# A change to a kernel

A Trainium2 kernel in raw Bass. Each change is traced through the code before it is run; then its result is given, and at the end why.

## The inputs

From the reference program:

~~~python
D_MODEL = 1024
BATCH = 1
SEQ = 256
DEPTH = 2
DEC_BATCH = 8
DEC_SEQ = 1
PAST_LEN = 2048
PAGE_SIZE = 128
GLA_HEADS = 4
GLA_DK = D_MODEL // 2 // GLA_HEADS
GLA_DV = D_MODEL // GLA_HEADS
GLA_RANK = 16
GLA_NORMALIZER = 16.0
GLA_CHUNK = 64
ATT_HEADS = 16
ATT_KV_HEADS = 4
ATT_DH = D_MODEL // ATT_HEADS
IDX_HEADS = 8
IDX_DH = 64
TOPK_MAX = 256
ATT_QBLK = 32
N_BUCKETS = 32
MAX_DISTANCE = 128
N_EXPERTS = 64
TOP_K = 8
N_GROUPS = 8
TOPK_GROUPS = 4
EXPERT_FF = 256
SHARED_FF = 256
ROUTE_SCALE = 2.5
MOE_BLK = 128
EPS = 1e-6
N_GLA_LAYERS = (DEPTH + 1) // 2
N_DSA_LAYERS = DEPTH // 2
kernel_name = 'gla_dsa_moe_hybrid_step'
~~~

The reference program's inputs, by name, type and shape:

~~~text
x_prompt: float32 [1, 256, 1024]
x_sample: float32 [8, 1, 1024]
c_prompt: float32 [1, 1024]
c_sample: float32 [8, 1024]
state_gla: float32 [1, 8, 4, 128, 256]
cache_k: float32 [1, 160, 128, 4, 64]
cache_v: float32 [1, 160, 128, 4, 64]
cache_idx_k: float32 [1, 160, 128, 64]
page_table: int32 [8, 16]
rel_bias: float32 [32, 16]
w_ada: float32 [2, 1024, 6144]
b_ada: float32 [2, 6144]
norm_mix: float32 [2, 1024]
norm_ffn: float32 [2, 1024]
norm_final: float32 [1024]
gla_w_in: float32 [1, 1024, 3088]
gla_w_g2: float32 [1, 16, 512]
gla_b_g2: float32 [1, 512]
gla_gnorm: float32 [1, 256]
gla_w_out: float32 [1, 1024, 1024]
dsa_w_in: float32 [1, 1024, 2120]
dsa_idx_ln_g: float32 [1, 64]
dsa_idx_ln_b: float32 [1, 64]
dsa_w_out: float32 [1, 1024, 1024]
moe_w_router: float32 [2, 1024, 64]
moe_router_bias: float32 [2, 64]
moe_w_gate: float32 [2, 64, 1024, 256]
moe_w_up: float32 [2, 64, 1024, 256]
moe_w_down: float32 [2, 64, 256, 1024]
shared_w_gate: float32 [2, 1024, 256]
shared_w_up: float32 [2, 1024, 256]
shared_w_down: float32 [2, 256, 1024]
~~~

## The kernel

This version passes the check below. Parts that the changes do not touch are left out, as marked.

~~~python
from contextlib import ExitStack
import math
import numpy as np
import concourse.bass as bass
from concourse import mybir
from concourse.bass import IndirectOffsetOnAxis, ds
F32 = mybir.dt.float32
BF16 = mybir.dt.bfloat16
I32 = mybir.dt.int32
U32 = mybir.dt.uint32
ALU = mybir.AluOpType
ACT = mybir.ActivationFunctionType
AX = mybir.AxisListType.X
P = 128
D = 1024
KT = D // P
SEQ, DEC = 256, 8
TOK = SEQ + DEC
TP = 3 * P
# ... lines 20 to 27 left out
AH, KVH, DH, IH, IDH = 16, 4, 64, 8, 64
# ... lines 29 to 38 left out
for _name, _w in (("ident", 128), ("tri", 128), ("gmask", 128), ("slot", 64), ("fold", 9), ("gtri", 64),
                  ("valid", 3), ("pcol", 1), ("jcol", 1), ("iota", NOV), ("scanm", 256),
                  ("m16", 128), ("rev", 128), ("expand", 128), ("cau", 128), ("row", 1), ("kvsel", 4), ("ones", 1), ("ones1024", 128),
                  ("blk64", 128), ("expt", 8), ("eps", 1)):
# ... lines 43 to 50 left out
def distance_onehot():
    c = np.zeros((32, 384), np.float32)
# ... lines 53 to 55 left out
def constants():
    c = {k: np.zeros((P, w), np.float32) for k, (_, w) in CONST.items()}
    p, f = np.arange(P)[:, None], np.arange(P)[None, :]
    c["ident"][:] = p == f
    c["tri"][:] = p < f
    c["gmask"][:] = (p // CH == f // CH) & (p <= f)
    c["slot"][:] = np.arange(CAP)[None, :] + 1
    c["fold"][:] = (p % 32) == np.arange(9)[None, :]
    g = np.arange(64)
    c["gtri"][:] = ((g % 8) < (g // 8))[None, :]
    c["valid"][:] = (np.arange(3)[None, :] * P + p) < TOK
    c["pcol"][:] = p
    c["jcol"][:] = (p >= CAP) + OOB
    c["iota"][:] = np.arange(NOV)[None, :]
    c["scanm"][:] = (np.arange(256) % CH != 0)[None, :]
    c["rev"][:] = p + f == P - 1
    c["m16"][:] = p // 16 == f // 16
    c["expand"][:8] = np.arange(128)[None, :] // 16 == np.arange(8)[:, None]
    c["expand"][32:40] = c["expand"][:8]
    c["kvsel"][:] = p % 32 // 4 == np.arange(4)[None, :]
    c["row"][:] = p % 8
    c["cau"][:] = np.where(f <= p, 0.0, NEG)
# ... lines 78 to 80 left out
    c["blk64"][:] = (p // 64 == f // 64) / 64
    c["expt"][:] = p // 16 == np.arange(8)[None, :]
    return np.concatenate([c[k] for k in CONST], axis=1)
DSAC = {}
_n = 0
for _name, _w in (("iota", 256), ("e8", 128), ("lb", 33), ("m0", 8), ("kslot", 2), ("left", 1), ("selfneg", 1), ("is15", 1),
                  ("par", 2), ("rbmask", 16), ("dist0", 1)):
    DSAC[_name] = (_n, _w)
    _n += _w
NDSAC = _n
DIGITS = [28 - 3 * i for i in range(10)] + [0]
NDSAI = 72
def dsa_constants():
    c = {k: np.zeros((P, w), np.float32) for k, (_, w) in DSAC.items()}
# ... lines 95 to 101 stand in the diff
    c["lb"][:, 32] = 1e6
    c["m0"][:] = (p % 32 < 16) & (2 * (p // 32) + p % 32 // 8 == np.arange(8)[None, :])
    c["kslot"][:] = p + P * np.arange(2)[None, :]
    c["left"][:] = PAST - PAGE * (p % 16)
    c["selfneg"][:] = np.where(p % 16 == 15, 0.0, -3e38)
    c["is15"][:] = p % 16 == 15
    c["par"][:] = np.where(p // 16 % 2 == np.arange(2)[None, :], 0.0, 1e6)
    c["rbmask"][:] = (p // 32 + 4 * (np.arange(16) // 8) == np.arange(16) % 8) * float(DH ** 0.5)
    c["dist0"][:] = p % 32 == 0
    return np.concatenate([c[k] for k in DSAC], axis=1)
def dsa_digits():
    row = np.zeros(NDSAI, np.int32)
    for i, shift in enumerate(DIGITS[:-1]):
        row[7 * i:7 * i + 7] = np.arange(1, 8) << shift
    row[70] = 1
    return np.broadcast_to(row, (P, NDSAI)).copy()
VROW = {"mix": 0, "ffn": 16, "final": 32, "gnorm": 40, "bg2": 42, "lng": 46, "lnb": 47}
def build(nc, ins, outs):
    ctx = ExitStack()
    with ctx:
# ... lines 122 to 124 left out
        def S(name):
            if name not in sems:
                sems[name] = ctx.enter_context(nc.semaphore(name))
            return sems[name]
# ... lines 129 to 140 left out
        def wait_alone(eng, name, value):
            eng.wait_ge(name, value)
            eng.sem_inc(S("passed"), 1)
        PS = ctx.enter_context(nc.psum_tensor("PS", [P, 8, 512], F32))
        cst = sb("cst", [P, NCONST])
        K = {k: cst[:, o:o + w] for k, (o, w) in CONST.items()}
        ring = sb("ring", [P, WS, 3, THIRD])
        xT = sb("xT", [P, KT, TOK])
        hT = sb("hT", [P, KT, TP])
# ... lines 150 to 164 left out
        def carver(width=AW):
            at = [0]
            def take(*shape, dt=F32):
                n = int(np.prod(shape))
# ... lines 169 to 183 left out
        dv = Chain(dve, "dve_chain")
# ... lines 185 to 210 left out
        def load_item(item, thirds):
            s, n = item
            if prior[item]:
                sp.wait_ge(S(f"slot_used{s}"), prior[item])
# ... lines 215 to 222 left out
        def cols(w, c0, n=256):
            return w[:, c0:c0 + n].rearrange("(k p) n -> p k n", p=P)
        def load_512(item, w, c0):
            s, n = item
            if prior[item]:
                sp.wait_ge(S(f"slot_used{s}"), prior[item])
            sp.dma_start(third(s, 0), cols(w, c0)).then_inc(S(f"slot_loaded{s}"), 16)
            for h in range(2):
                sp.dma_start(third(s, 1)[:, 4 * h:4 * h + 4, :], cols(w, c0 + 256)[:, 4 * h:4 * h + 4, :]).then_inc(S(f"slot_loaded{s}"), 16)
        def wide(s):
            return ring[:, s, :, :].rearrange("p t n -> p (t n)").rearrange("p (k n) -> p k n", k=KT)
        def load_wide(item, w, c0):
            s, n = item
            if prior[item]:
                sp.wait_ge(S(f"slot_used{s}"), prior[item])
            src = w[:, c0:c0 + 768].rearrange("(k p) n -> p k n", p=P)
# ... lines 239 to 249 left out
        after = [(it_sh[0][0] + i) % WS for i in range(1, WS)]
# ... lines 251 to 256 left out
        it_dsa = plan(3, at=[sa, sb_, sc_])
# ... lines 258 to 298 left out
        def pe_setup():
            pe.wait_ge(S("setup_in"), N_SETUP)
            pe.wait_ge(S("c_silu"), 1)
            for k in range(KT):
                m = pe.transpose(PS[:, 0, 16 * k:16 * k + 9], crow2[0:9, k * P:(k + 1) * P], K["ident"][0:9, 0:9])
            m = pe.transpose(PS[:, 1, 0:48], vrow[0:48, :], K["ident"][0:48, 0:48])
            pe.wait_ge(S("page_rep"), 1)
            pe.transpose(PS[:, 1, 160:168], ptx[0:DEC, :], K["ident"][0:DEC, 0:DEC])
# ... lines 307 to 343 left out
        def pe_ada_rows(l, i, b=0):
# ... lines 345 to 358 left out
            m.then_inc(S(f"slot_used{s}"), 1)
# ... lines 360 to 368 left out
        def pe_next_rows(i):
# ... lines 370 to 380 left out
            m.then_inc(S(f"slot_used{s}"), 1)
# ... lines 382 to 389 left out
        def act_next_rows(i):
            s, _ = it_ada[1][i]
            act.wait_ge(S(f"slot_used{s}"), prior[it_ada[1][i]] + 1)
# ... lines 393 to 406 left out
        def act_ada(l, items=range(8), b=0):
            if l and 0 in items:
                act.wait_ge(S("route_dve"), RD["mask"] + 1)
            for i in items:
                item = it_ada[l][i]
                n = 8 * l + i
                act.wait_ge(S(f"slot_used{item[0]}"), prior[item] + 1)
# ... lines 414 to 430 left out
        def pe_late_rows(i, b, b2=None):
# ... lines 432 to 441 left out
            if i < 7:
                pe.sem_inc(S(f"slot_used{s}"), 1)
# ... lines 444 to 448 left out
        def pe_late_fold(i, b, c0):
# ... lines 450 to 455 left out
            if i == 7:
                pe.wait_ge(S("mod_fold"), 16)
                pe.sem_inc(S(f"slot_used{s}"), 1)
# ... lines 459 to 546 left out
        def act_shift(n, l, part):
            shift = modT2[:, l, 24 * part:24 * part + 8, :]
            for k in range(KT):
                act.wait_ge(S("h_scaled"), KT * (n - 1) + k + 1)
                act.activation(hT[:, k, 0:SEQ], hT[:, k, 0:SEQ], ACT.Identity, bias=shift[:, k, 0:1]).then_inc(S("h_ready"), 1)
# ... lines 552 to 595 left out
        def pe_gla():
# ... lines 597 to 606 left out
            for m_ in range(24):
# ... lines 608 to 622 left out
                if m_ % 6 == 5:
                    pe.wait_ge(S("proj"), m_ + 1)
                    pe.sem_inc(S(f"slot_used{item[0]}"), 1)
# ... lines 626 to 738 left out
        def pe_sample_o(b):
            pe.wait_ge(S("sstate"), b + 1)
            for h in range(GH):
                m = pe.matmul(PS[32 * h:32 * h + DEC, 0, 0:GDV], qm[:, h, b, :], sbuf[b % NS][:, h, :], start=False, stop=(b == DEC - 1),
                              skip_group_check=True)
# ... lines 744 to 751 left out
        def pe_out_proj(items, src, n):
            for k in range(KT):
# ... lines 754 to 765 left out
                if k % 4 == 3:
                    pe.wait_ge(S("mix_out"), 8 * n + k + 1)
                    pe.sem_inc(S(f"slot_used{item[0]}"), 1)
            for k in range(KT - 2, KT):
                pe_norm_tile(2 * n + 1, k)
        def dve_out_proj(n):
# ... lines 772 to 775 left out
            for k in range(KT):
                dve.wait_ge(S("mix_out"), 8 * n + k + 1)
                add_gated(k, PS[:, 4 + k % 4, :], modT2[:, n], 16, tmp)
                dve.sem_inc(S("mix_added"), 1)
            dve.sem_inc(S("x_new"), 1)
        def dve_gla():
# ... lines 782 to 784 left out
            for m_ in range(16):
# ... lines 786 to 794 left out
                if m_ == 5:
# ... lines 796 to 800 left out
                    dve.tensor_tensor(d4, c4, c4[:, :, 31:32].broadcast_to([P, GH * 4, CH]), ALU.subtract).then_inc(S("gla_dve"), 1)
                if m_ == 9:
                    dve.wait_ge(S("exps"), 2)
                    dve.tensor_tensor(d4, c4, c4[:, :, 63:64].broadcast_to([P, GH * 4, CH]), ALU.subtract).then_inc(S("gla_dve"), 1)
# ... lines 805 to 1036 left out
        def sp_experts_first(l):
            for u in range(WS):
                s, n = it_ex[l][u]
                sp.wait_ge(S(f"slot_used{s}"), prior[it_ex[l][u]])
# ... lines 1041 to 1060 left out
        def pe_route(l):
# ... lines 1062 to 1153 left out
            pe.sem_inc(S(f"slot_used{s}"), 1)
# ... lines 1155 to 1213 left out
        def pe_add_pair(l, m, par, parts):
            if 0 in parts:
                pe.wait_ge(M(l, "oh"), m + 1)
# ... lines 1217 to 1224 left out
        def pe_body(l, i, n, h2, u, s, wsem, wval, over):
# ... lines 1226 to 1250 left out
            pe.transpose(PS[:, 5, 256:384], hm[b], K["ident"]).then_inc(M(l, "th"), 1)
# ... lines 1252 to 1257 left out
            pe.wait_ge(M(l, "hT"), n + 1)
# ... lines 1259 to 1326 left out
        def dve_route(l):
# ... lines 1328 to 1342 left out
            dve.sem_inc(S("route_dve"), 1)
# ... lines 1344 to 1417 left out
        def dve_list(l, i):
            dve.wait_ge(S("sel_used"), PER["sel_used"] * l + i + 1)
            g = slice(7 * i, 7 * i + 7)
            for b in range(2):
                q = slice(CAP * b, CAP * b + CAP)
# ... lines 1423 to 1431 left out
        def dve_rows(l, par, m, j):
            q = slice(512 * j, 512 * j + 512)
# ... lines 1434 to 1440 left out
            dve.scalar_tensor_tensor(out=ysb[par][:, q], in0=ysb[par][:, q], scalar=wv[:, par:par + 1], in1=yw[:, 0, q], op0=ALU.mult, op1=ALU.subtract).then_inc(part, 1)
# ... lines 1442 to 1444 left out
            dve.tensor_tensor(yw[:, 2, q], ysb[par][:, q], yw[:, 1, q], ALU.subtract).then_inc(M(l, "split"), 1)
        def dve_experts(l):
            def body(i, n, h2, u, over):
# ... lines 1448 to 1454 left out
                if b == 0:
# ... lines 1456 to 1460 left out
                    dve.tensor_scalar(OH[par], iot, LW[:, ds(h2, 1), 0], None, ALU.is_equal).then_inc(M(l, "oh"), 1)
# ... lines 1462 to 1466 left out
                if isinstance(n, int):
# ... lines 1468 to 1471 left out
                    elif n == 3:
# ... lines 1473 to 1477 left out
        def dve_combine(l, n2):
# ... lines 1479 to 1491 left out
            dve.tensor_tensor(xT[:, :, SEQ:TOK], xT[:, :, SEQ:TOK], mix8, ALU.add)
            for k in range(KT):
                if k % 4 == 0:
                    dve.wait_ge(S("acc_T"), 5 * l + (k // 4 + 4))
                dve.scalar_tensor_tensor(out=xT[:, k, P:SEQ], in0=turned(1, k), scalar=modT2[:, l, 40 + k, 0:1],
                                         in1=xT[:, k, P:SEQ], op0=ALU.mult, op1=ALU.add).then_inc(S("ffn_added"), 1)
# ... lines 1498 to 1500 left out
            dve.sem_inc(S("x_new"), 1)
# ... lines 1502 to 1506 left out
        def act_route(l):
            act.copy(eT[0:NE, TOK:TP], hT[0:NE, 0, TOK:TP])
# ... lines 1509 to 1523 left out
        def act_experts(l):
            def body(i, n, h2, u, over):
# ... lines 1526 to 1531 left out
                act.copy(hTt[b], PS[:, 5, 256:384]).then_inc(M(l, "hT"), 1)
# ... lines 1533 to 1538 left out
                q = slice(CAP * b, CAP * b + CAP)
# ... lines 1540 to 1567 left out
        bias_d = nc.dram_tensor("bias_rows", (AH, 384), F32, kind="Internal").ap()
# ... lines 1569 to 1587 left out
        qiT = tk(4, TOK)
        kiT = tk(TOK)
        kvt = tk(4, 256)
        ktk, vtk = kvt[:, 0:2], kvt[:, 2:4]
        kitk = tk(2, IDH)
        k8, v8 = tk(256), tk(256)
        ki8 = tk(IDH)
        wtk = tk(2, IH)
        wiT = tk(TOK)
# ... lines 1597 to 1607 left out
        gteq, pre, low, selm = tk(2), tk(3), tk(4), tk(2)
# ... lines 1609 to 1612 left out
        kin2 = tk(4)
        Sc = tk(129)
        cumv = tk(130)
        lowtri = tk(P)
        X1 = tk(4096)
        X2 = tk(4 * 384)
        X3 = tk(4096)
        Mb_ = X1.rearrange("p (h f) -> p h f", h=AH)
        raw6 = X1[:, 0:2048].rearrange("p (s n) -> p s n", s=2)
        Rl = X1[:, 2048:4096]
        sc, sw = X2[:, 0:384], X2[:, 384:768]
        rl = [X2[:, 768:1152], X2[:, 1152:1536]]
# ... lines 1625 to 1630 stand in the diff
        A2.append(hT[:, 0:4, 0:2 * P])
        PTs = [X3[:, 2048 + 1024 * i:2048 + 1024 * i + 1024].rearrange("p (s g n) -> p s g n", s=2, g=4) for i in range(2)]
        eq_, gt_, scan_ = (X3[:, 129 * i:129 * i + 129] for i in range(3))
        junk = [X3[:, 2048 + 129 * i:2048 + 129 * i + 129] for i in range(15)]
        OH2 = X3[:, 1024:1536].rearrange("p (s n) -> p s n", s=2)
        ohtmp = X3[:, 1536:1792]
        Qs = X1[:, 0:2304].rearrange("p (q n) -> p q n", q=2)
        RB = X1[:, 2304:2560].rearrange("p (g n) -> p g n", g=2)
        OHt = X1[:, 2560:3072].rearrange("p (h b n) -> p h b n", h=2, b=DEC)
        OHb = X1[:, 3072:3584].rearrange("p (h g n) -> p h g n", h=2, g=2)
        GE = X2[:, 0:528].rearrange("p (t n) -> p t n", n=33)
        Sx = X2[:, 528:786]
        PT = X2[:, 788:1044].rearrange("p (h c) -> p h c", h=2)
        Osel = X2[:, 1044:1300]
        selfP = X2[:, 1300:1308]
        KTs = [X3[:, 514 * i:514 * i + 514].rearrange("p (q n) -> p q n", q=2) for i in range(4)]
        DC = {k: mrow[:, o:o + w] for k, (o, w) in DSAC.items()}
        digs = mrow[:, NDSAC:NDSAC + NDSAI].bitcast(I32)
        slot_flat = lambda s: ring[:, s, :, :].rearrange("p t n -> p (t n)")
        raw = [slot_flat(hold_raw[0])[:, 2048 * u:2048 * u + 2048].rearrange("p (s n) -> p s n", s=2) for u in range(3)] + [raw6]
        Kg = slot_flat(hold_k[0])[:, 0:4096].rearrange("p (h b n) -> p h b n", h=2, b=DEC)
# ... lines 1652 to 1660 stand in the diff
        def dve_at(eng, name):
            eng.wait_ge(S("dsa_dve"), DVE_STEP[name])
        def sp_dsa():
            s, n = it_dsa[0]
            src = w_dsa[:, 1536:2120].rearrange("(k p) n -> p k n", p=P)
            for k0, k1 in ((0, 3), (3, 6), (6, 8)):
                sp.dma_start(wide_a(s)[:, k0:k1, :], src[:, k0:k1, :]).then_inc(S(f"slot_loaded{s}"), 16)
            for i in range(2):
                s, n = it_dsa[1 + i]
                src = w_dsa[:, 512 * i:512 * i + 512].rearrange("(k p) n -> p k n", p=P)
                for k0 in (0, 4):
# ... lines 1672 to 1675 left out
            sp.dma_start(mrow[:, 0:NDSAC], ins["dsac"]).then_inc(S("dsa_in"), 16)
            sp.dma_start(digs, ins["dsai"]).then_inc(S("dsa_in"), 16)
            for g in range(4):
                sp.dma_start(relb4[32 * g:32 * g + 32, :], ins["rel_bias"]).then_inc(S("dsa_in"), 16)
            sp_ada(1, [4])
            sp.wait_ge(S("bias_out"), 16)
            pe_at(sp, "chunk")
# ... lines 1683 to 1685 left out
        def wide_a(s):
            return slot_flat(s)[:, 0:KT * 584].rearrange("p (k n) -> p k n", k=KT)
        def sp_dout(i):
            load_512(it_dout[i], ins["dsa_w_out"][0], 512 * i)
        def pool_keys():
            rows = ins["cache_idx_k"][0].rearrange("a (r t) d -> (a r) (t d)", t=16)
            pool.wait_ge(S("setup_taken"), 2)
            for b in range(DEC):
                if b == 6:
                    pool.wait_ge(S("x_new"), 3)
                pool.indirect_dma_start(out=raw[b // 2][:, b % 2, :], out_offset=None, in_=rows,
                                        in_offset=IndirectOffsetOnAxis(ap=prow[:, b:b + 1], axis=0)).then_inc(S("keys_in"), 16)
        def pool_rows():
            rows = [ins[n][0].rearrange("a t h d -> (a t) (h d)") for n in ("cache_k", "cache_v")]
            dve_at(pool, "idx")
            for dst, src, name, hold in ((Kg, rows[0], "kg_in", hold_k), (Vg, rows[1], "vg_in", hold_v)):
                pool.wait_ge(S(f"slot_used{hold[0]}"), hold[1])
                for h in range(2):
                    for b in range(DEC):
                        pool.indirect_dma_start(out=dst[:, h, b, :], out_offset=None, in_=src,
                                                in_offset=IndirectOffsetOnAxis(ap=phys[:, h, b:b + 1], axis=0)).then_inc(S(name), 16)
                    pool.wait_ge(S(name), 16 * DEC * (h + 1))
        TILES = [("ki", 0, 0)] + [("qi", 0, i) for i in range(4)]
# ... lines 1709 to 1724 stand in the diff
            w = wide_a(s) if it == 0 else wide(s)
# ... lines 1726 to 1734 stand in the diff
                c0 = P * g if kind == "qi" else 512 + P * g
                m = pe.matmul(PS[:, tile_bank(j), 0:TOK], w[:, k, c0:c0 + P], hT[:, k, 0:TOK], start=(k == 0), stop=(k == KT - 1))
            m.then_inc(S("dproj"), 1)
            if j in (10, 16):
                pe.wait_ge(S("dproj"), j + 1)
                pe.sem_inc(S(f"slot_used{s}"), 1)
        def pe_dsa():
            pe_warm(7)
# ... lines 1743 to 1771 stand in the diff
                    m = pe.matmul(PS[:, h % 4, P * T:P * T + P * (T + 1)], qiT[r, h // 2, T * P:(T + 1) * P], kiT[r, 0:P * (T + 1)], start=True, stop=True)
# ... lines 1773 to 1785 stand in the diff
                for u in range(4):
                    m = pe.matmul(PS[32 * u:32 * u + 32, c, :], Qidx[:, u, :], KTc[c % 2][:, u, :], start=True, stop=True, skip_group_check=True)
                m.then_inc(S("kscore"), 1)
            turn_keys(0)
            for h in range(4, IH):
                own_scores(h)
            for c in range(4):
                pe.wait_ge(S("keys_act"), 2 * c + 2)
                pe.wait_ge(S("keys_dve"), 2 * c + 2)
                if c < 3:
                    turn_keys(c + 1)
                score_keys(c)
            for u in range(4):
                m = pe.matmul(PS[32 * u:32 * u + 32, 4, 0:1], Qidx[:, u, :], kin2[:, u:u + 1], start=True, stop=True, skip_group_check=True)
            m.then_inc(S("dsa_pe"), 1)
            pe.wait_ge(S("keys_T"), 4)
            pe.sem_inc(S(f"slot_used{hold_raw[0]}"), 1)
            pe.wait_ge(S("krelu"), 5)
            for c in range(16):
                for o in range(2):
                    pe.matmul(PS[64 * o:64 * o + 64, 5, 0:P], Bm[:, 15 - c + 64 * o:79 - c + 64 * o], Rl[:, P * c:P * c + P],
                              start=(c == 0), stop=(c == 15), skip_group_check=True)
            for o in range(2):
                m = pe.matmul(PS[64 * o:64 * o + 64, 5, P:P + 1], Bm[:, 64 * o:64 * o + 64], rself, start=True, stop=True, skip_group_check=True)
            m.then_inc(S("dsa_pe"), 1)
            for j in range(5, 15):
# ... lines 1812 to 1814 left out
                elif j == 12:
                    pe_late_fold(4, 1, 256)
            pe_late_rows(5, 2)
            dve_at(pe, "gteq")
            pe.matmul(PS[:, 0, 0:2], lowtri, gteq, start=True, stop=True)
            pe.matmul(PS[:, 0, 2:3], K["m16"], gteq[:, 0:1], start=True, stop=True).then_inc(S("dsa_pe"), 1)
# ... lines 1821 to 1823 left out
            pe.wait_ge(S("dproj_act"), 16)
            pe.wait_ge(S("mod_T"), 14)
            dve_at(pe, "oh")
            for b in range(DEC):
                for h in range(2):
                    q = slice(32 * (b // 2), 32 * (b // 2) + 32)
                    m = pe.matmul(PS[:, b, 130 * h:130 * h + 130], OH2[q, b % 2, P * h:P * h + P], cumv[q, :], start=True, stop=True)
            m.then_inc(S("dsa_pe"), 1)
            def logits(it):
# ... lines 1833 to 1835 left out
                r = slice(64 * (kv % 2), 64 * (kv % 2) + 64)
                for g in range(4):
                    dst = PS[:, g // 2, 256 * (g % 2):256 * (g % 2) + 2 * P] if T else PS[:, it % 2, P * g:P * g + P]
                    pe.matmul(dst, qT[r, (kv // 2) * 4 + g, T * P:(T + 1) * P], kT[r, kv // 2, 0:P * (T + 1)],
                              start=(g % (2 if T else 4) == 0), stop=False, skip_group_check=True)
                if it == 0:
                    pe.wait_ge(S("Mb"), 64)
                if T:
                    for b in range(2):
                        m = pe.matmul(bank(b), K["rev"], Mb_[:, 4 * kv + 2 * b:4 * kv + 2 * b + 2, :], start=False, stop=True, skip_group_check=True)
                else:
                    m = pe.matmul(bank(it % 2), K["rev"], Mb_[:, 4 * kv:4 * kv + 4, P:2 * P], start=False, stop=True, skip_group_check=True)
                m.then_inc(S("asc"), 1)
            def turn_probs(it):
# ... lines 1850 to 1853 left out
                for st in range(T + 1):
                    for g in range(4):
                        m = pe.transpose(PS[:, 4 + 2 * b2 + st, g * P:(g + 1) * P], A2[it % 3][:, g, st * P:(st + 1) * P], K["ident"])
# ... lines 1857 to 1868 left out
            dve_at(pe, "four_picked")
            logits(0)
            logits(1)
            dve_at(pe, "idx")
            for T in range(2):
                for i in range(2):
                    pe.transpose(PS[:, 4, 256 * T + P * i:256 * T + P * i + P], kT[:, i, T * P:(T + 1) * P], K["ident"])
                    pe.transpose(PS[:, 5, 256 * T + P * i:256 * T + P * i + P], vTt[:, i, T * P:(T + 1) * P], K["ident"])
                pe.transpose(PS[:, 6, 64 * T:64 * T + 64], kiT[0:64, T * P:(T + 1) * P], K["ident"][0:64, 0:64])
            for i in range(2):
                pe.transpose(PS[0:DEC, 7, P * i:P * i + P], kT[:, i, SEQ:TOK], K["ident"])
                pe.transpose(PS[0:DEC, 7, 256 + P * i:256 + P * i + P], vTt[:, i, SEQ:TOK], K["ident"])
            pe.transpose(PS[0:DEC, 6, 128:192], kiT[0:64, SEQ:TOK], K["ident"][0:64, 0:64]).then_inc(S("dsa_pe"), 1)
# ... lines 1882 to 1892 left out
            dve_at(pe, "oht")
            for h in range(2):
                for g in range(2):
                    m = pe.transpose(PS[:, 1, (2 * h + g) * P:(2 * h + g + 1) * P], OHt[:, h, 4 * g:4 * g + 4, :].rearrange("p b n -> p (b n)"), K["ident"])
            m.then_inc(S("dsa_pe"), 1)
            pe.wait_ge(S("kg_in"), 16 * 16)
            def turn_rows(b):
                if b >= 4:
                    pe.wait_ge(S("krow_sb"), b - 3)
                for Pq in range(2):
                    for h in range(2):
                        m = pe.transpose(PS[:, 4 + (b + 1) % 4, (2 * Pq + h) * P:(2 * Pq + h + 1) * P], Kg[:, h, b, P * Pq:P * Pq + P], K["ident"])
# ... lines 1905 to 1908 left out
            dve_at(pe, "Qs")
            pe.wait_ge(S("ohb_sb"), 1)
            for b in range(DEC):
# ... lines 1912 to 1916 left out
                for Pq in range(2):
                    m = pe.matmul(PS[:, 0, 0:257], Qs[:, Pq, b * P:(b + 1) * P], KTs[b % 4][:, Pq, :], start=(b == 0 and Pq == 0), stop=False, skip_group_check=True)
                m.then_inc(S("klogit"), 1)
            for g in range(2):
                for h in range(2):
                    pe.matmul(PS[:, 0, P * h:P * h + P], RB[:, g, :], OHb[:, h, g, :], start=False, stop=False, skip_group_check=True)
                pe.matmul(PS[:, 0, 256:257], RB[:, g, :], DC["dist0"], start=False, stop=False, skip_group_check=True)
            pe.matmul(PS[:, 0, 255:257], K["m16"], selm, start=False, stop=True, skip_group_check=True).then_inc(S("dsa_pe"), 1)
            pe.wait_ge(S("klogit"), DEC)
            pe.sem_inc(S(f"slot_used{hold_k[0]}"), 1)
            pe.wait_ge(S("att_o_sb"), 2)
            pe_warm(3)
            dve_at(pe, "sprob")
            for h in range(2):
                m = pe.transpose(PS[:, 2, P * h:P * h + P], Sx[:, P * h:P * h + P], K["ident"])
            m.then_inc(S("dsa_pe"), 1)
            pe.matmul(PS[0:DEC, 3, 0:P], selfP, K["ident"], start=True, stop=True).then_inc(S("dsa_pe"), 1)
            dve_at(pe, "pn_sb")
            def sums(b):
                return PS[32 * (b % 4):32 * (b % 4) + AH, 1, 256 * (b // 4):256 * (b // 4) + 256]
            for b in range(DEC):
                pe.matmul(sums(b), Pn[0:DEC, AH * b:AH * (b + 1)], v8[0:DEC, :], start=(b < 4), stop=False, skip_group_check=True)
            pe.wait_ge(S("pt_sb"), 1)
            pe.wait_ge(S("vg_in"), 16 * 16)
            for h in range(2):
                for b in range(DEC):
                    m = pe.matmul(sums(b), PT[:, h, AH * b:AH * (b + 1)], Vg[:, h, b, :], start=False, stop=(h == 1), skip_group_check=True)
            m.then_inc(S("dsa_pe"), 1)
            pe_at(pe, "so_done")
            pe.sem_inc(S(f"slot_used{hold_v[0]}"), 1)
            pe_warm(3)
            dve_at(pe, "osel")
            for b8 in range(2):
                m = pe.transpose(PS[:, 0, b8 * P:(b8 + 1) * P], Osel[:, b8 * P:(b8 + 1) * P], K["ident"])
            m.then_inc(S("dsa_pe"), 1)
# ... lines 1952 to 1963 stand in the diff
            dve.tensor_copy(pgb, pgcol[:])
            dve.wait_ge(S("ki_rms"), 1)
            dv(dve.reciprocal(lrs, lrs))
# ... lines 1967 to 1974 stand in the diff
                q = slice(64 * o, 64 * o + 64)
                for r in range(2):
                    ins_ = dve.tensor_copy(Qidx[q, :, 8 * o + r:8 * o + 8:2], PS[q, 6 + r, 0:32].rearrange("p (i u s) -> p s u i", i=4, s=2)[:, o])
                dve.tensor_copy(kin2[q, :], kiT[q, SEQ:TOK].rearrange("p (u s) -> p u s", s=2)[:, :, o])
            ins_.then_inc(S("dsa_dve"), 1)
            pe_at(dve, "w_turn")
            dve.tensor_copy(wtk, PS[:, 4, 0:16].rearrange("p (t h) -> p t h", h=IH))
            dv(dve.tensor_tensor(Bm[:, 15:143:16], PS[:, 4, 16:24], DC["m0"], ALU.mult))
            dve.sem_inc(S("dsa_dve"), 1)
            def weigh(h):
                dve.wait_ge(S("relu"), h + 1)
                for T in range(2):
                    c = slice(P * T, P * T + P * (T + 1))
                    if h:
                        ins_ = dve.scalar_tensor_tensor(out=sc[:, c], in0=rl[h % 2][:, c], scalar=wtk[:, T, h:h + 1], in1=sc[:, c], op0=ALU.mult, op1=ALU.add)
                    else:
                        ins_ = dve.tensor_scalar(sc[:, c], rl[0][:, c], wtk[:, T, 0:1], None, ALU.mult)
# ... lines 1992 to 2021 left out
            pe_at(dve, "chunk")
            dve.tensor_copy(Sc[:, 0:P], PS[:, 5, 0:P])
            dv(dve.tensor_tensor(Sc[:, P:P + 1], PS[:, 5, P:P + 1], DC["selfneg"], ALU.add))
            dve.sem_inc(S("dsa_dve"), 1)
# ... lines 2026 to 2045 left out
            dve.tensor_scalar(gt_, Sc, ubitsf, None, ALU.is_gt, ALU.add, accum_out=gteq[:, 0:1])
            dve.tensor_scalar(eq_, Sc, ubitsf, None, ALU.is_equal, ALU.add, accum_out=gteq[:, 1:2]).then_inc(S("dsa_dve"), 1)
            dve_at(dve, "gteq")
# ... lines 2049 to 2051 left out
            pe_at(dve, "prefix")
            dv(dve.tensor_copy(pre, PS[:, 0, 0:3]))
            dv(dve.tensor_scalar(low[:, 0:1], pre[:, 2:3], -1.0, 256.0, ALU.mult, ALU.add))
            dve.tensor_tensor(low[:, 1:2], low[:, 0:1], pre[:, 1:2], ALU.subtract)
# ... lines 2056 to 2060 left out
            dve.tensor_scalar(cumv[:, 0:P], scan_[:, 0:P], low[:, 2:3], None, ALU.add)
            dve.tensor_tensor(low[:, 3:4], low[:, 2:3], scan_[:, P:P + 1], ALU.add)
            dve.tensor_scalar(cumv[:, P:P + 1], pgb, float(PAGE), None, ALU.mult)
            dve.tensor_copy(cumv[:, P + 1:P + 2], DC["left"])
            dve.tensor_scalar(selm[:, 0:1], gt_[:, P:P + 1], NEG, None, ALU.mult)
            dv(dve.tensor_scalar(first2, DC["par"], low[:, 2:3], None, ALU.add))
            dv(dve.scalar_tensor_tensor(out=selm[:, 1:2], in0=DC["is15"], scalar=NEG, in1=selm[:, 0:1], op0=ALU.mult, op1=ALU.subtract))
            for s in range(2):
                dv(dve.tensor_scalar(ohtmp, DC["iota"], first2[:, s:s + 1], None, ALU.is_ge))
                dv(dve.scalar_tensor_tensor(out=OH2[:, s, :], in0=DC["iota"], scalar=low[:, 3:4], in1=ohtmp, op0=ALU.is_lt, op1=ALU.mult))
            dve_late(5, 3, 256)
            dve.sem_inc(S("dsa_dve"), 1)
# ... lines 2073 to 2077 left out
            pe_at(dve, "picked")
            picked = PS[:, :, 0:260].rearrange("p b (h x) -> p h b x", h=2)
            dve.tensor_copy(base_, picked[:, :, :, P])
            dv(dve.tensor_copy(left, picked[:, :, :, P + 1]))
            for b in range(DEC):
                for h in range(2):
                    ins_ = dve.tensor_scalar(X3[:, 2048 + P * (8 * h + b):2048 + P * (8 * h + b) + P], PS[:, b, 130 * h:130 * h + P], DC["kslot"][:, h:h + 1], None, ALU.is_le, ALU.add, accum_out=pos[:, h, b:b + 1])
                if b == 3:
                    ins_.then_inc(S("dsa_dve"), 1)
            dv(ins_)
            dv(dve.scalar_tensor_tensor(out=phys, in0=pos, scalar=float(PAGE - 1), in1=base_, op0=ALU.min, op1=ALU.add))
            dv(dve.tensor_tensor(left, left, pos, ALU.subtract))
            dve.sem_inc(S("dsa_dve"), 1)
# ... lines 2091 to 2116 left out
            dv(dve.tensor_tensor(GE, bc(flat16(left), 2, 33), bc(DC["lb"], 1, 16), ALU.is_ge))
            dve.tensor_tensor(OHt.rearrange("p h b n -> p (h b) n"), GE[:, :, 0:32], GE[:, :, 1:33], ALU.subtract).then_inc(S("dsa_dve"), 1)
            dve.tensor_tensor(RB.rearrange("p g (b h) -> p (g b) h", h=AH), bc(relb4, 1, 16), bc(DC["rbmask"], 2, AH), ALU.mult)
            dv(dve.memset(Qs, 0.0))
            for Pq in range(2):
                for r in range(2):
                    q = slice(64 * r, 64 * r + 64)
                    dst = Qs[q, Pq, :].rearrange("p (b x) -> p b x", x=144)[:, :, (2 * Pq + r) * 4:(2 * Pq + r) * 4 + 4]
                    ins_ = dve.tensor_copy(dst, qT[q, 4 * Pq:4 * Pq + 4, SEQ:TOK].rearrange("p g b -> p b g"))
            ins_.then_inc(S("dsa_dve"), 1)
            dve_late(6, 4, 256)
            pe_at(dve, "slogit")
            dv(dve.tensor_reduce(mxn[:, 0:1], PS[:, 0, 0:257], AX, ALU.max))
            dve.tensor_scalar(mxn[:, 3:4], mxn[:, 0:1], -(DH ** -0.5), None, ALU.mult).then_inc(S("dsa_dve"), 1)
# ... lines 2131 to 2133 left out
            dve.tensor_scalar(selfP, K["expt"], Sx[:, 256:257], None, ALU.mult).then_inc(S("dsa_dve"), 1)
            pe_at(dve, "pn")
            dve.tensor_copy(Pn[0:DEC, :], PS[0:DEC, 3, 0:P]).then_inc(S("dsa_dve"), 1)
            pe_at(dve, "so_done")
# ... lines 2138 to 2145 left out
            dve.tensor_copy(copies[:, :, 1], copies[:, :, 0]).then_inc(S("dsa_dve"), 1)
            pe_at(dve, "osel_T")
            for r in range(2):
                q = slice(64 * r, 64 * r + 64)
                ins_ = dve.tensor_copy(oT[q, :, SEQ:TOK], PS[q, 0, 0:256].rearrange("p (b h) -> p h b", h=32)[:, r:AH:2, :])
            ins_.then_inc(S("mix_in"), 1)
        def act_dsa():
            def evict(j):
                dst = [kiT] + [qiT[:, i] for i in range(4)] + [qT[:, i] for i in range(4)] + [kT[:, 0], kT[:, 1]] + [qT[:, i] for i in range(4, 8)] + [vTt[:, 0], vTt[:, 1]]
                act.wait_ge(S("dproj"), j + 1)
                act.copy(dst[j], PS[:, tile_bank(j), 0:TOK]).then_inc(S("dproj_act"), 1)
            for j in range(1, 5):
                evict(j)
                if j == 2:
                    pe_at(act, "ki_var")
                    act.activation(lrs, PS[:, 5, 0:TOK], ACT.Sqrt, bias=K["eps"]).then_inc(S("ki_rms"), 1)
            def key_relu(c):
                act.activation(Rl.rearrange("p (g r t) -> p t g r", r=8, t=16)[:, 4 * c:4 * c + 4], bank(c).rearrange("p (t g r) -> p t g r", t=4, r=8),
                               ACT.Relu, scale=IDH ** -0.5).then_inc(S("krelu"), 1)
            def relu(h):
# ... lines 2166 to 2168 left out
                act.activation(rl[h % 2], PS[:, h % 4, 0:384], ACT.Relu, scale=IDH ** -0.5).then_inc(S("relu"), 1)
# ... lines 2170 to 2186 left out
            act.activation(rself, PS[:, 4, 0:1], ACT.Relu, scale=IDH ** -0.5).then_inc(S("krelu"), 1)
# ... lines 2188 to 2236 left out
            for b in range(DEC):
# ... lines 2238 to 2241 left out
                act.copy(KTs[b % 4][:, :, 256], kT[:, :, SEQ + b]).then_inc(S("krow_sb"), 1)
# ... lines 2243 to 2249 left out
        def dve_final():
            for h in range(2):
# ... lines 2252 to 2255 left out
                ins_.then_inc(S("dsa_dve"), 1)
            dve.wait_ge(S("dsa_pe"), PE_STEP["rows1"])
            dve.tensor_copy(orow[1], PS[:, 4:6, :].rearrange("p b n -> p (b n)")).then_inc(S("dsa_dve"), 1)
        def act_final():
            for T in (0, 2):
                n = P if T < 2 else DEC
                act.wait_ge(S("dsa_pe"), PE_STEP[f"rows{T}"])
                act.copy(orow[T][0:n, :], PS[0:n, 2 + 2 * T:4 + 2 * T, :].rearrange("p b n -> p (b n)")).then_inc(S("tok_rows"), 1)
        def pe_final():
            pe_warm(6)
            for T in range(TT):
                n = P if T < 2 else DEC
                if T < 2:
                    pe.wait_ge(S("dsa_dve"), DVE_STEP[f"final{T}"])
                for k in range(KT):
                    m = pe.transpose(PS[0:n, 2 + 2 * T + k // 4, (k % 4) * P:(k % 4 + 1) * P], fin[:, k, T * P:T * P + n], K["ident"])
                m.then_inc(S("dsa_pe"), 1)
        def sp_final():
            for T in range(TT):
                n = P if T < 2 else DEC
                if T == 1:
                    sp.wait_ge(S("dsa_dve"), DVE_STEP["row1"])
# ... lines 2278 to 2322 left out
        def _(dve_):
            dve_setup()
            dve.sem_inc(S("setup_taken"), 1)
            dve.sem_inc(S("x_new"), 1)
# ... lines 2327 to 2406 left out
~~~

## The check

Each version is built for the chip and then run in the instruction-level simulator with its race detector on. The run must end, and the outputs must be finite and agree with the reference within bounds. A version can fail by a data race, a semaphore race, a deadlock, NaN or inf, wrong values, a read of memory that it has not written, or a refusal by the build. The simulator fills memory that was never written with NaN and refuses most reads of bytes that still belong to an earlier tile.

## Change 1, to the kernel above

~~~diff
--- before.py
+++ after.py
@@ -95,7 +95,7 @@
     p = np.arange(P)[:, None]
     c["iota"][:] = np.arange(256)[None, :]
     x = np.arange(P)
-    c["e8"][:8] = ((x % 32 < 16) & (x % 8 == np.arange(8)[:, None]))
+    c["e8"][64:72] = ((x % 32 < 16) & (x % 8 == np.arange(8)[:, None]))
     buckets = [bucket(d) for d in range(PAST + 2)]
     for j in range(32):
         c["lb"][:, j] = next(d for d in range(PAST + 2) if buckets[d] >= j)
@@ -1625,6 +1625,8 @@
         bq = ktk.rearrange("p t n -> p (t n)")
         Bm = bq[:, 0:144]
         Qidx = bq[:, 160:288].rearrange("p (u x) -> p u x", x=32)
+        centre, ki_raw = cumv[0:IDH, 0:P], rl[1][0:IDH, 0:TOK]
+        wi_rows = slice(IDH, IDH + IH)
         dsq, lrs = rl[0][:, 0:TOK], rl[1][:, 0:TOK]
         KTc = [X3[:, 2048 * i:2048 * i + 2048].rearrange("p (u n) -> p u n", u=4) for i in range(2)]
         A2 = [X3[:, 1024 * i:1024 * i + 1024].rearrange("p (g n) -> p g n", g=4) for i in range(2)]
@@ -1652,9 +1654,9 @@
         Vg = slot_flat(hold_v[0])[:, 0:4096].rearrange("p (h b n) -> p h b n", h=2, b=DEC)
         def steps(*names):
             return {n: i + 1 for i, n in enumerate(names)}
-        PE_STEP = steps("ki_mean", "ki_var", "wi", "qi_both", "w_turn", "self", "chunk", "prefix", "picked", "kv_T",
+        PE_STEP = steps("ki_centre", "ki_var", "qi_both", "w_turn", "self", "chunk", "prefix", "picked", "kv_T",
                         "ohb", "slogit", "p_turn", "pn", "so_done", "osel_T", "rows0", "rows1", "rows2")
-        DVE_STEP = steps("ki_sq", "ki_ln", "wi_sb", "Qidx", "B", "S", "gteq", "oh", "four_picked", "idx", "oht", "Qs", "snmax", "sprob",
+        DVE_STEP = steps("wi_sb", "ki_sq", "ki_ln", "Qidx", "B", "S", "gteq", "oh", "four_picked", "idx", "oht", "Qs", "snmax", "sprob",
                          "pn_sb", "osel", "final0", "final1", "row1")
         def pe_at(eng, name):
             eng.wait_ge(S("dsa_pe"), PE_STEP[name])
@@ -1709,16 +1711,14 @@
         for _i in range(2):
             TILES += [("q", 1 + _i, g) for g in range(4)] + [("kv", 1 + _i, g) for g in range(2)]
         def tile_bank(j):
-            return j % 4 if j < 5 else 4 + (j + 1) % 4
+            return j if j < 5 else 4 + (j + 1) % 4
         def pe_tile(j):
             kind, it, g = TILES[j]
             item = it_dsa[it]
             s = item[0]
             if j in (0, 5, 11):
                 item_ready(pe, item)
-            if j == 1:
-                pe.wait_ge(S("dproj_dve"), 1)
-            elif j == 8:
+            if j == 8:
                 dve_at(pe, "S")
             elif j >= 9:
                 pe.wait_ge(S("dproj_act"), j - 4)
@@ -1726,9 +1726,12 @@
             for k in range(KT):
                 if j == 0:
                     pe_chunk(2, k)
-                if kind in ("q", "ki"):
+                if kind == "ki":
+                    m = pe.matmul(PS[0:IDH + IH, 0, 0:TOK], w[:, k, 512:584], hT[:, k, 0:TOK], start=(k == 0), stop=(k == KT - 1))
+                    continue
+                if kind == "q":
                     for r in range(2):
-                        c0 = 512 if kind == "ki" else 256 * r + 64 * g
+                        c0 = 256 * r + 64 * g
                         m = pe.matmul(PS[64 * r:64 * r + 64, tile_bank(j), 0:TOK], w[:, k, c0:c0 + 64],
                                       hT[:, k, 0:TOK], start=(k == 0), stop=(k == KT - 1), skip_group_check=True)
                     continue
@@ -1743,29 +1746,16 @@
             for j in range(5):
                 pe_tile(j)
                 if j == 1:
-                    pe.matmul(PS[:, 5, 0:TOK], K["blk64"], kiT, start=True, stop=True).then_inc(S("dsa_pe"), 1)
+                    pe.wait_ge(S("dproj_dve"), 1)
+                    pe.matmul(PS[:, 5, 0:TOK], centre, ki_raw, start=True, stop=True).then_inc(S("dsa_pe"), 1)
                 elif j == 2:
                     dve_at(pe, "ki_sq")
                     pe.matmul(PS[:, 5, 0:TOK], K["blk64"], dsq, start=True, stop=True).then_inc(S("dsa_pe"), 1)
-            s = it_dsa[0][0]
-            for k in range(KT):
-                m = pe.matmul(PS[0:IH, 4, 0:TOK], wide_a(s)[:, k, 576:584], hT[:, k, 0:TOK], start=(k == 0), stop=(k == KT - 1))
-            m.then_inc(S("dsa_pe"), 1)
-            pe_at(pe, "wi")
-            pe.sem_inc(S(f"slot_used{s}"), 1)
-            pe.wait_ge(S("dproj_act"), 4)
-            for r in range(2):
-                q = slice(64 * r, 64 * r + 64)
-                for o in range(2):
-                    m = pe.matmul(PS[64 * o:64 * o + 64, 6 + r, 0:32], K["ident"][q, q], qiT[q, :, SEQ:TOK], start=True, stop=True)
-            m.then_inc(S("dsa_pe"), 1)
-            dve_at(pe, "wi_sb")
-            pe.wait_ge(S("dsa_in"), 16 * 6)
-            for T in range(2):
-                pe.transpose(PS[:, 4, 8 * T:8 * T + 8], wiT[0:IH, T * P:(T + 1) * P], K["ident"][0:IH, 0:IH])
-            pe.matmul(PS[:, 4, 16:24], DC["e8"][0:IH, :], wiT[0:IH, SEQ:TOK], start=True, stop=True).then_inc(S("dsa_pe"), 1)
+            dve_at(pe, "ki_ln")
             def own_scores(h):
-                if h >= 4:
+                if h < 4:
+                    pe.wait_ge(S("dproj_act"), max(h, 1))
+                else:
                     pe.wait_ge(S("relu"), h - 3)
                 r = slice(64 * (h % 2), 64 * (h % 2) + 64)
                 for T in range(2):
@@ -1773,13 +1763,24 @@
                 m.then_inc(S("isc"), 1)
             for h in range(4):
                 own_scores(h)
+            pe.wait_ge(S("dproj"), 5)
+            pe.sem_inc(S(f"slot_used{it_dsa[0][0]}"), 1)
+            pe.wait_ge(S("dproj_act"), 4)
+            for r in range(2):
+                q = slice(64 * r, 64 * r + 64)
+                for o in range(2):
+                    m = pe.matmul(PS[64 * o:64 * o + 64, 6 + r, 0:32], K["ident"][q, q], qiT[q, :, SEQ:TOK], start=True, stop=True)
+            m.then_inc(S("dsa_pe"), 1)
+            pe.wait_ge(S("dsa_in"), 16 * 6)
+            for T in range(2):
+                pe.transpose(PS[:, 4, 8 * T:8 * T + 8], wiT[wi_rows, T * P:(T + 1) * P], K["ident"][wi_rows, wi_rows])
+            pe.matmul(PS[:, 4, 16:24], DC["e8"][wi_rows, :], wiT[wi_rows, SEQ:TOK], start=True, stop=True).then_inc(S("dsa_pe"), 1)
             dve_at(pe, "B")
             pe.wait_ge(S("keys_in"), 16 * DEC)
             def turn_keys(c):
                 for u in range(4):
                     for t in range(4):
-                        for o in range(2):
-                            m = pe.matmul(PS[64 * o:64 * o + 64, 4 + u, t * P:(t + 1) * P], raw[u][:, o, 256 * c + 64 * t:256 * c + 64 * t + 64], K["ident"], start=(t == 0), stop=True, skip_group_check=True)
+                        m = pe.transpose(PS[:, 4 + u, t * P:(t + 1) * P], raw[u][:, :, 256 * c + 64 * t:256 * c + 64 * t + 64], K["ident"])
                 m.then_inc(S("keys_T"), 1)
             def score_keys(c):
                 pe.wait_ge(S("relu"), 5 + c)
@@ -1952,12 +1953,15 @@
             pe.wait_ge(S("mix_in"), 2)
             pe_out_proj(it_dout, oT, 1)
         def dve_dsa():
+            for o in range(2):
+                dve.tensor_scalar(centre[:, IDH * o:IDH * o + IDH], K["ident"][0:IDH, 0:IDH], 1 / IDH, None, ALU.subtract)
             dve.wait_ge(S("dproj"), 1)
-            dve.tensor_copy(kiT, PS[:, 0, 0:TOK]).then_inc(S("dproj_dve"), 1)
+            dve.tensor_copy(ki_raw, PS[0:IDH, 0, 0:TOK]).then_inc(S("dproj_dve"), 1)
+            dve.tensor_scalar(wiT[wi_rows, :], PS[wi_rows, 0, 0:TOK], IH ** -0.5, None, ALU.mult).then_inc(S("dsa_dve"), 1)
             dve.memset(bq[:, 0:288], 0.0)
             dve.memset(cnt7, 0.0)
-            pe_at(dve, "ki_mean")
-            dv(dve.tensor_tensor(kiT, kiT, PS[:, 5, 0:TOK], ALU.subtract))
+            pe_at(dve, "ki_centre")
+            dv(dve.tensor_copy(kiT, PS[:, 5, 0:TOK]))
             dve.tensor_tensor(dsq, kiT, kiT, ALU.mult).then_inc(S("dsa_dve"), 1)
             dve.tensor_tensor(lowtri, K["m16"], K["tri"], ALU.mult)
             dve.wait_ge(S("page_in"), 16)
@@ -1967,8 +1971,6 @@
             dv(dve.tensor_tensor(kiT, kiT, lrs, ALU.mult))
             dve.tensor_scalar(kiT, kiT, vT[:, 46:47], vT[:, 47:48], ALU.mult, ALU.add).then_inc(S("dsa_dve"), 1)
             dve_at(dve, "ki_ln")
-            pe_at(dve, "wi")
-            dve.tensor_scalar(wiT[0:IH, :], PS[0:IH, 4, 0:TOK], IH ** -0.5, None, ALU.mult).then_inc(S("dsa_dve"), 1)
             dve.wait_ge(S("dsa_in"), 16 * 6)
             pe_at(dve, "qi_both")
             for o in range(2):
~~~

### Trace

1. Hunks in order.
 - `e8`: host rows move from 0:8 to 64:72.
 - Views: `centre` is `cumv[0:64, 0:128]`, `ki_raw` is `rl[1][0:64, 0:264]`, `wi_rows` is partitions 64:72.
 - Step tables: PE loses `wi` and renames `ki_mean`; DVE moves `wi_sb` to first place.
 - `tile_bank`: tile 4 goes from bank 0 to bank 4.
 - `pe_tile`: the wait at j == 1 goes; the `ki` tile becomes one matmul of 72 columns into `PS[0:72, 0, 0:264]`.
 - `pe_dsa` start: the `ki_centre` matmul into bank 5; the separate `wi` matmuls go; `own_scores(0..3)` runs ahead of `qi_both` and `w_turn`, with new `dproj_act` waits; the slot release waits on `dproj`.
 - `w_turn`: operands on partitions 64:72.
 - `turn_keys`: two matmuls become one transpose.
 - `dve_dsa`: builds `centre`, copies `ki_raw`, scales `wiT` from bank 0, copies `kiT` from bank 5.

2. Combined projection. The source slice `w_dsa[:, 1536:2120]` has 584 columns. The old code took ki at 512:576 and wi at 576:584. Now `w[:, k, 512:584]` gives ki on output partitions 0:64 and wi on 64:72. N is 264, below 512, and the output starts at partition 0. The `continue` leaves `m` set, so `m.then_inc(S("dproj"), 1)` follows the k = 7 matmul. Tiles qi and kv still reach `c0 = P * g if kind == "qi" else 512 + P * g`. This closes.

3. Centring arithmetic. `tensor_scalar(centre[...], K["ident"][0:IDH, 0:IDH], 1 / IDH, None, ALU.subtract)` gives I - 1/64, for columns 0:64 and again for 64:128. With `ki_raw` as the moving operand (64 rows), output row m and row 64 + m are both ki minus its mean over 64 rows. That equals the earlier duplicated kiT less the `blk64` mean. `kiT` is then a copy of bank 5, and `dv(...)` orders it before the square. Values agree.

4. Who writes `centre` before PE reads it? DVE writes it twice, then copies `ki_raw` with `.then_inc(S("dproj_dve"), 1)`. PE waits `dproj_dve` 1 before the matmul. The DVE queue is strict FIFO by the Trainium skill's PSUM page, and a held or drained successor does not finish ahead of its predecessors; the passing code also signals the last of four `Qs` copies for all of them. That use is not proof, but the increment does sit on the last producer in the chain.
 Is `cumv` still someone else's memory, since the writes precede `dve.wait_ge(S("dproj"), 1)`? The pool engine's gather into `raw6`, in the same carved area, waits for `x_new` 3. DVE raises that itself at the end of `dve_combine(0)`, after its `acc_T` waits, and then runs `dve_dsa` behind it. The carving of earlier phases is left out, so no overlap is established. The later writes to `cumv` come after `prefix`, long after `ki_centre`.

5. `ki_raw` shares bytes with `lrs`. ACT writes `lrs` after `pe_at(act, "ki_var")`. `ki_var` follows PE's `dve_at(pe, "ki_sq")`, and `ki_sq` follows DVE's `pe_at(dve, "ki_centre")`. The read of `ki_raw` is therefore complete. `ki_var` overwrites bank 5 only after the DVE copy, by the same `ki_sq`.

6. Step numbers. PE increments: `ki_centre` 1, `ki_var` 2, `qi_both` 3, `w_turn` 4, then self 5. DVE increments: wiT 1, dsq 2, kiT affine 3, `Qidx` 4, Bm 5. These match `steps("wi_sb", "ki_sq", "ki_ln", "Qidx", "B", ...)` and the PE list. No increment sits out of order.

7. Bank reuse by hand. Tiles 0..4 use banks 0..4. `own_scores(0)` writes bank 0, read by DVE for `ki_raw` and `wiT`; PE waits `dve_at(pe, "ki_ln")` = 3, after both. h = 1 writes bank 1 and waits `dproj_act` 1, which is evict(1). h = 2 waits 2, evict(2), bank 2 and `qiT[:, 1]`. h = 3 waits 3, evict(3), bank 3, and its query is the same `qiT[:, 1]`. h = 4 reads `qiT[:, 2]`, covered by the intervening `dproj_act` 4, and bank 0 is guarded by `relu` 1.
 Is bank 4 free for tile 4? The old wi matmul wrote bank 4 directly after tile 4, behind the same `ki_sq` wait, though only in partitions 0:8. DVE has finished its earlier work there by `ki_sq`, and ACT has passed its `h_ready` work by then. The next writer, `w_turn`, comes after `pe.wait_ge(S("dproj_act"), 4)`, so evict(4) has read it. Tile 7 returns to bank 4 only after the keys phase.

8. Do the early score blocks loosen `rl`? relu(0) overwrites `dsq` in `rl[0]`, and relu(1) overwrites `lrs`. Both need `isc`, raised after `ki_ln`; `ki_ln` is after `ki_var` has read `dsq` and after DVE has consumed `lrs`. The order holds without the old `wi_sb` wait. The opening lines of `relu` are left out.

9. Cycle check. PE: tile 1, wait `dproj_dve`, `ki_centre`, tile 2, wait `ki_sq`, `ki_var`, tiles 3 and 4, wait `ki_ln`. DVE needs `dproj` 1, `ki_centre`, `ki_rms`. ACT needs `dproj` 2, 3, then `ki_var`, then 4 and 5. Each is issued before PE waits on its result. PE then waits `dproj_act` 4 after four score blocks; evict(3) and evict(4) depend on tiles and on `ki_var`, all issued by then. DVE waits `qi_both` and `w_turn` before weighing, and PE issues both without needing any weighing. `dproj` reaches 5 with tile 4, so the release `pe.sem_inc` follows every read of that slot. No cycle.

10. `w_turn` operands. `wiT[64:72, ...]` and `ident[64:72, 64:72]` share start partition 64, one of the allowed row starts; the identity block is a true 8 by 8 identity. DVE wrote exactly `wiT[wi_rows, :]` from `PS[64:72, 0]`, same start partition on both sides. `e8[64:72]` matches the host constant and `mrow` is awaited by `dsa_in` 96. All three matmuls are one row tile, so bank 4 sees no two row tiles at once. `qi_both` keeps its two row tiles in banks 6 and 7.

11. `turn_keys`. The input is [128, 2, 64], steps 1024 and 1, 128 stationary columns in all. Output partition 64·o + n matches the old two halves. Both sides are fp32. The page says a transpose is `in.T @ identity`, and several whole-region starts in one bank clear bits but not data, so the four column blocks survive. Whether the builder takes an input with two free dims is the open point: every other transpose in the printed lines has one free dim, while a matmul does take `Mb_[:, 4 * kv + ...:..., :]` with two. Dim 0 alone carries partitions, so the access pattern is legal for the engine. Bank 4 to 7 readers are behind `dve_at(pe, "B")`, and later rounds behind `keys_act` and `keys_dve`.

12. Weighing. No certain fault appears. The riskiest new access is the early write of `centre` into carved memory, closed as far as printed by DVE's own `x_new` 3 that precedes it; next is the two-dim transpose operand, a possible refusal with no line against it. The reuse of bank 0 by `own_scores(0)` is closed by `dve_at(pe, "ki_ln")`. The forecast is that the version passes.

Verdict before the run: it passes the check (chance of passing: 82 in 100).

### Result

The version was refused by the build.

~~~text
AssertionError: matmul: the stationary operand (lhsT) lowers to [[24576, 128], [1024, 2], [1, 64]], which must be a [K, M] pattern with exactly one free dimension (got 3 dims including the partition dim); slice or rearrange lhsT so its free dims merge (the compiler back end: "RHS AP can only have one free dimension")
  line 2305, in build: @block.tensor
  line 2318, in _: pe_dsa()
  line 1790, in pe_dsa: turn_keys(0)
  line 1783, in turn_keys: m = pe.transpose(PS[:, 4 + u, t * P:(t + 1) * P], raw[u][:, :, 256 * c + 64 * t:256 * c + 64 * t + 64], K["ident"])
~~~

## Trying a fix

Step 11 left this point open. The message's `[[24576, 128], [1024, 2], [1, 64]]` is `raw[u][:, :, ...]` in `turn_keys(0)`: two free dims, 1024 elements apart, that cannot merge in a stationary operand. A repair needs one free dim each, so two 64-column matmuls over `o`, with the gather layout kept.

~~~diff
--- before.py
+++ after.py
@@ -1781,5 +1781,6 @@
                 for u in range(4):
                     for t in range(4):
-                        m = pe.transpose(PS[:, 4 + u, t * P:(t + 1) * P], raw[u][:, :, 256 * c + 64 * t:256 * c + 64 * t + 64], K["ident"])
+                        for o in range(2):
+                            m = pe.matmul(PS[64 * o:64 * o + 64, 4 + u, t * P:(t + 1) * P], raw[u][:, o, 256 * c + 64 * t:256 * c + 64 * t + 64], K["ident"], start=(t == 0), stop=True, skip_group_check=True)
                 m.then_inc(S("keys_T"), 1)
             def score_keys(c):
~~~

Each stationary operand is now 128 partitions by 64 contiguous columns, the form that built before, and `keys_T` still rises once per call. The other new stationary slices, `w[:, k, 512:584]`, `centre` and the `wi_rows` views, have one free dim. The refusal may have hidden a later fault: the early write of `centre` into carved memory, or a left-out use of a renamed step. Both look unlikely, so passing is favoured. Chance of passing: 82 in 100.

The patched version passed the check.

The run confirms that the split stationary operand builds and that the rest of the change passes the check; on a chip the patched version was not run. The patch cures the fault. It gives up one part of the change, the single transpose per block in `turn_keys`, and keeps the combined projection, the centring matmul and the earlier score blocks. No other printed stationary operand needs mending.

## Why change 1 failed

The rule comes from the builder: outside `DoubleRow` modes, a stationary operand must lower to one free dimension, and a transpose's data operand is lowered as the stationary one. Two free dims, each with a count above 1, merge only where the outer step equals the inner step times the inner count, here 1 times 64; the outer step here is 1024. Before the change the integer index `o` dropped the `s` dim of `raw[u]`, so each matmul met the rule.

On a chip. The build refuses this version, so no program exists and nothing reaches a chip.

The trace in hindsight. Step 11 reached the exact line and its steps, then left open whether the builder takes two free dims. It leaned on `Mb_[:, 4 * kv + 2 * b:4 * kv + 2 * b + 2, :]`, which stands third in `pe.matmul(bank(b), K["rev"], Mb_[...])` and is therefore the moving operand. The step did note that every other printed transpose has one free dim. Those inputs are stationary operands, so they were the fitting comparison and spoke against the new line. "Dim 0 alone carries partitions" says nothing about the count of free dims, so "legal for the engine" did not follow from it.

The printed code gave a sharper sign: the `OHt` transpose has `.rearrange("p b n -> p (b n)")` on its input, merging dims before the transpose, and the removed lines split `raw` by `o`. Step 12 then called the operand a possible refusal "with no line against it", which these lines contradict, and still forecast a pass.

The lines traced in steps 4 to 10 did not bring about the refusal: the patched version keeps them all, differs only in `turn_keys`, and passes the check.

To carry over. When a change merges several matmuls into one transpose or matmul (outside `DoubleRow` modes), write out the stationary operand's free dims as [step, count] and check that they merge into one, the outer step equal to the inner step times the inner count; a two-dim moving operand elsewhere is no precedent for it.
